# A change to a kernel

A Trainium2 kernel in Tile. Each change is traced through the code before it is run; then its result is given, and at the end why.

## The inputs

From the reference program:

~~~python
D_MODEL = 1024
BATCH = 1
SEQ = 512
DEPTH = 1
CHUNK = 64
CONV_CH = D_MODEL
CONV_WIDTH = 31
SG_WIDTH = D_MODEL
SG_HEADS = 8
SG_HEAD_DIM = SG_WIDTH // SG_HEADS
SG_BLOCK = 128
N_GROUPS = 4
EXPERTS_PER_GROUP = 8
N_EXPERTS = N_GROUPS * EXPERTS_PER_GROUP
TOP_K = 2
D_EXPERT = D_MODEL // 2
EXPERT_BLOCK = 256
IN_COLS = 2 * CONV_CH + 2 * SG_WIDTH + 2 * D_MODEL
EPS = 1e-6
N_HEADS_A = 8
HEAD_DIM_A = 64
N_IDX_HEADS = 16
IDX_DIM = 64
TOPK_MAX = 256
N_HEADS_B = 8
QK_NOPE_DIM = 64
QK_ROPE_DIM = 32
V_DIM_B = 64
Q_LORA = 384
KV_LORA = 256
D_MIX = N_HEADS_A * HEAD_DIM_A + N_HEADS_B * V_DIM_B
D_FF = 2816
ROPE_THETA = 10000.0
Q_BLOCK = 128
PROJ_SIZES = (
    N_HEADS_A * HEAD_DIM_A,
    HEAD_DIM_A,
    HEAD_DIM_A,
    N_IDX_HEADS * IDX_DIM,
    IDX_DIM,
    N_IDX_HEADS,
    Q_LORA,
    KV_LORA,
    QK_ROPE_DIM,
)
D_PROJ = sum(PROJ_SIZES)
_drawn_inputs = setup_inputs
def setup_inputs(seed=0):
    out = dict(first_inputs(seed))
    for name, value in second_inputs(seed + 1).items():
        if name != "x":
            out[name + "_2"] = value
    return out
def setup_inputs(seed=0):
    import zlib
    import numpy as np
    out = dict(_drawn_inputs(seed))
    spreads = {}
    factors = {'conv_ln_g': 2.897,
     'sg_ln_g': 3.708,
     'sg_ln_b': 3.307,
     'b_sg': 4.55,
     'b_router_group': 3.818,
     'b_router_expert': 4.312,
     'g_q_lat_2': 5.801,
     'g_kv_lat_2': 3.269,
     'g_ffn2_2': 3.158}
    for name, (base, spread) in spreads.items():
        noise = np.random.default_rng([zlib.crc32(name.encode()), seed]).standard_normal(out[name].shape)
        drawn = base * np.exp(spread * noise) if base else spread * noise
        out[name] = __import__('jax').numpy.asarray(drawn.astype(out[name].dtype))
    for name, factor in factors.items():
        out[name] = (out[name] * factor).astype(out[name].dtype)
    return out
~~~

## The kernel

This version passes the check below. Parts that the changes do not touch are left out, as marked.

~~~python
import math
from contextlib import ExitStack
import concourse.bass as bass
import concourse.tile as tile
from concourse import mybir
F32 = mybir.dt.float32
F32R = mybir.dt.float32r
I32 = mybir.dt.int32
AF = mybir.ActivationFunctionType
ALU = mybir.AluOpType
AX = mybir.AxisListType.X
DRAM = bass.MemoryType.DRAM
PSUM = bass.MemoryType.PSUM
T, D = 512, 1024
NT = T // 128
ND = D // 128
NE, NG, EG, DE = 32, 4, 8, 512
FF = 2816
NF = FF // 128
CW = 31
EPS = 1e-6
BIG = 1.0e30
TAKEN = -3.0e38
TOPK = 128
CONV_LATER = 2000
FFN_FIRST = 2
VLN_LATER = 150
LN_AT = (1, 4, 5)
OUT_AT = (2, 5, 8, 11)
MOE_LOADS, MOE_FIRST = 12, 16
MOE_MORE = {3: 20, 5: 24, 7: 26}
LAST = 2
EVERY = 1
AHEAD = 2
RAW = 2
SP_LAG = 4
EARLY = 100
NI, HA, HB = 16, 8, 8
IDX_SCALE = (NI * 64) ** -0.5
OOB = 1 << 20
VECS = [("norm_mix_g", 8), ("b_in", 48), ("conv_b", 8), ("conv_ln_g", 8), ("conv_ln_b", 8),
        ("b_conv_out", 8), ("b_sg_out", 8), ("b_out", 8), ("norm_ffn_g", 8), ("sg_ln_g", 8), ("sg_ln_b", 8), ("norm_final_g", 8),
        ("g_ffn1_2", 8), ("g_mix_2", 8), ("g_ffn2_2", 8), ("g_final_2", 8), ("g_q_lat_2", 3),
        ("g_kv_lat_2", 2), ("conv_w", 8 * CW)]
VOFF, _o = {}, 0
for _n, _w in VECS:
    VOFF[_n] = _o
    _o += _w
NV = _o
C_ID, C_U, C_IE, C_ID32, C_ID4, C_TOK, C_SLOT, NC_ = 0, 128, 256, 288, 320, 324, 328, 456
class Blocks:
    def __init__(self, tiles, n, w=512):
        self.tiles, self.n, self.w, self.per = tiles, n, w, 2048 // w
    def __getitem__(self, k):
        t, j = divmod(k, self.per)
        return self.tiles[t][:, j * self.w:(j + 1) * self.w]
class Stream:
    def __init__(self, net, items, loads, ahead):
        self.net, self.items, self.loads, self.ahead = net, items, loads, ahead
        self.raw, self.q, self.nl, self.ns, self.at = {}, [], 0, 0, 0
    def load(self, n):
        while self.nl < min(n, len(self.items)):
            key, fetch, _ = self.items[self.nl]
            if key not in self.raw:
                self.raw[key] = fetch()
            self.nl += 1
    def split(self, n):
        while self.ns < min(n, len(self.items)):
            self.load(self.ns + 1)
            key, _, view = self.items[self.ns]
            self.q.append(self.net.wtile(view(self.raw[key])))
            self.ns += 1
    def __next__(self):
        self.at += 1
        self.load(self.at + self.loads)
        self.split(self.at + self.ahead)
        return self.q.pop(0)
class Net:
    def __init__(self, tc, ctx, A, out):
        self.tc, self.nc, self.A, self.out, self.ctx = tc, tc.nc, A, out, ctx
        nc = self.nc
        ec = ctx.enter_context
        self.const = ec(tc.tile_pool(name="const", bufs=1))
        self.p8 = ec(tc.tile_pool(name="p8", bufs=16))
        self.p4 = ec(tc.tile_pool(name="p4", bufs=4))
        self.p2 = ec(tc.tile_pool(name="p2", bufs=5))
        self.wp = ec(tc.tile_pool(name="wp", bufs=3))
        self.sm = ec(tc.tile_pool(name="sm", bufs=2))
        self.pp = ec(tc.tile_pool(name="pp", bufs=8, space=PSUM))
        self.dr = ec(tc.tile_pool(name="dr", bufs=1, space=DRAM))
        c = self.const
        self.x = c.tile([128, ND, T], F32, name="x")
        self.vec = c.tile([128, NV], F32, name="vec")
        nc.scalar.dma_start(self.vec, A["vec"])
        self.cc = c.tile([128, NC_], F32, name="cc")
        nc.scalar.dma_start(self.cc, A["cc"])
        self.ident = self.cc[:, C_ID:C_ID + 128]
        self.ones = c.tile([128, 128], F32, name="ones")
        nc.vector.memset(self.ones, 1.0)
        self.table = self.dr.tile([T * NE, 4], I32, name="table")
        self.hrow = self.dr.tile([T, D], F32, name="hrow")
        self.yrow = self.dr.tile([2 * T, D], F32, name="yrow")
        self.pay = c.tile([128, NT, 2, 4], I32, name="pay")
        self.nsplit, self.every = 0, 1 << 30
        self.g12 = c.tile([128, ND], F32, name="g12")
        o1, o2 = VOFF["norm_final_g"], VOFF["g_ffn1_2"]
        nc.vector.tensor_tensor(self.g12, self.vec[:, o1:o1 + ND], self.vec[:, o2:o2 + ND], op=ALU.mult)
    def load_x(self):
        for k in range(ND):
            self.nc.sync.dma_start(self.x[:, k, :], self.A["x"][:, k, :])
    def v(self, name, k):
        o = VOFF[name] + k
        return self.vec[:, o:o + 1]
    def t8(self, shape, dt=F32):
        return self.p8.tile(shape, dt, name="t8", tag="t8")
    def t4(self, shape, dt=F32):
        return self.p4.tile(shape, dt, name="t4", tag="t4")
    def t2(self, n=512, dt=F32):
        return self.p2.tile([128, n], dt, name="t2", tag="t2")
    def s(self, name, shape, dt=F32, bufs=None):
        return self.sm.tile(shape, dt, name=name, tag=name, bufs=bufs)
    def keep(self, name, shape, dt=F32):
        return self.ph.tile(shape, dt, name=name, tag=name, bufs=1)
    def phase(self):
        return self.tc.tile_pool(name="ph", bufs=1)
    def ps(self):
        return self.pp.tile([128, 512], F32, name="ps", tag="ps")
    def blocks(self, n, dt=F32, w=512):
        return Blocks([self.t8([128, 2048], dt) for _ in range(-(-n * w // 2048))], n, w)
    def hilo(self, hi, lo, src):
        nc = self.nc
        nc.scalar.copy(hi, src)
        nc.vector.tensor_tensor(lo, src, hi.bitcast(F32), op=ALU.subtract)
    def half(self, hi, lo, src, g):
        a = self.nc.scalar.mul(hi, src, g)
        b = self.nc.vector.scalar_tensor_tensor(lo, src, g, hi.bitcast(F32), op0=ALU.mult, op1=ALU.subtract)
        return a, b
    def square(self, acc, src, first, scale=1.0):
        t = acc if first else self.t2()
        self.nc.scalar.activation(t, src, AF.Square, scale=scale)
        if not first:
            self.nc.vector.tensor_tensor(acc, acc, t, op=ALU.add)
    def wtile(self, view):
        shape = list(view.shape)
        wh = self.wp.tile(shape, F32R, name="wh", tag="wh")
        wl = self.wp.tile(shape, F32R, name="wl", tag="wl")
        self.nc.scalar.copy(wh, view)
        self.nsplit += 1
        eng = self.nc.gpsimd if self.nsplit % self.every == 0 else self.nc.vector
        eng.tensor_tensor(wl, view, wh.bitcast(F32), op=ALU.subtract)
        return wh, wl
    def stream(self, items, loads=4, ahead=2):
        return Stream(self, items, loads, ahead)
    def load8(self, src):
        def f():
            r = self.t8(list(src.shape))
            self.nc.sync.dma_start(r, src)
            return r
        return f
    def load4(self, src):
        def f():
            r = self.t4(list(src.shape))
            self.nc.sync.dma_start(r, src)
            return r
        return f
    def stat_items(self, name, src, ncol):
        return [((name, m // 2), self.load8(src[m // 2]),
                 (lambda r, h=m % 2: r[:, :, h * 128:h * 128 + 128])) for m in ncol]
    def mm3(self, acc, a, b, first, last):
        mm = self.nc.tensor.matmul
        mm(acc, a[1], b[0], start=first, stop=False)
        mm(acc, a[0], b[1], start=False, stop=False)
        mm(acc, a[0], b[0], start=False, stop=last)
# ... lines 174 to 186 left out
    def colsum(self, *sqs):
        p = self.ps()
        for n, sq in enumerate(sqs):
            for i in range(NT):
                self.nc.tensor.matmul(p[:, 2 * i:2 * i + 2], sq[:, i * 128:i * 128 + 128],
                                      self.ones[:, 0:2], start=n == 0 and i == 0, stop=n == len(sqs) - 1,
                                      skip_group_check=True)
        return p[:, 0:8].rearrange("p (a b) -> p a b", b=2)[:, :, 0]
    def rows(self, r):
        p = self.ps()
        for i in range(NT):
            self.nc.tensor.matmul(p[:, i * 128:i * 128 + 128],
                                  r[:, i:i + 1].to_broadcast([128, 128]), self.ident,
                                  start=True, stop=True)
        return p
    def bcast(self, r, nm):
        o = self.keep(nm, [128, 512])
        self.nc.scalar.copy(o, self.rows(r))
        return o
    def sumsq(self, blocks, n, scale=lambda k: 1.0):
        nc = self.nc
        acc = self.t2()
        for k in range(n):
            self.square(acc, blocks(k), k == 0, scale(k))
        return acc
    def rstd(self, accs, n, nm):
        nc = self.nc
        v = self.s("var", [128, NT])
        nc.vector.tensor_scalar(v, self.colsum(*accs), 1.0 / n, EPS, op0=ALU.mult, op1=ALU.add)
        return self.rsqrt(v, NT, nm)
    def halves(self, g):
        nc = self.nc
        xh, xl = self.blocks(ND, F32R), self.blocks(ND, F32R)
        for k in range(ND):
            self.half(xh[k], xl[k], self.x[:, k, :], g(k))
        return xh, xl
    def rms(self):
        return self.rstd([self.sumsq(lambda k: self.x[:, k, :], ND)], D, "rtok")
    def mixer(self):
        nc, A = self.nc, self.A
        mul, add, sub = ALU.mult, ALU.add, ALU.subtract
        w1 = A["w_in"]
        items = self.stat_items("w1", w1, range(16))
        for c in range(8, 12):
            for h in range(2):
                items.append((("w1", c), self.load8(w1[c]),
                              (lambda r, h=h: r[:, 4 * h:4 * h + 4, :])))
        items += self.stat_items("w1", w1, range(24, 48))
        for nm in ("w_sg_out", "w_conv_out", "w_out"):
# ... lines 236 to 239 left out
        st.load(4)
        g = lambda k: self.v("norm_mix_g", k)
        sq = self.t2()
        rh, rl = self.blocks(ND, F32R), self.blocks(ND, F32R)
        ws = [st.q.pop(0) for _ in range(2)]
        raw = [self.ps() for _ in range(2 * RAW)]
        for k in range(ND):
# ... lines 247 to 249 left out
            for (wh, wl), acc in zip(ws, raw):
                self.mm3(acc, (wh[:, k], wl[:, k]), (rh[k], rl[k]), k == 0, k == ND - 1)
        st.at += 2
        with self.tc.high_priority(offset=EARLY):
            rbc = self.bcast(self.rstd([sq], D, "rtok"), "rbc")
        for acc in raw[2:]:
            wh, wl = next(st)
            for k in range(ND):
                self.mm3(acc, (wh[:, k], wl[:, k]), (rh[k], rl[k]), k == 0, k == ND - 1)
        xh, xl = self.blocks(ND, F32R), self.blocks(ND, F32R)
        for k in range(ND):
            t = self.t2()
            nc.vector.scalar_tensor_tensor(t, self.x[:, k, :], g(k), rbc, op0=mul, op1=mul)
            self.hilo(xh[k], xl[k], t)
        def proj():
            if raw:
                t = self.t2()
                nc.vector.tensor_tensor(t, raw.pop(0), rbc, op=mul)
                return t
            wh, wl = next(st)
            acc = self.ps()
            for k in range(ND):
                self.mm3(acc, (wh[:, k], wl[:, k]), (xh[k], xl[k]), k == 0, k == ND - 1)
            return acc
        y = self.blocks(ND)
        sm = self.keep("ysum", [128, 512])
        for c in range(ND):
# ... lines 277 to 279 left out
            if c % 3 == 0:
                gps = self.t8([128, 3, 544])
                nc.gpsimd.memset(gps[:, :, 0:32], 0.0)
            gp = gps[:, c % 3, :]
# ... lines 284 to 286 left out
            with self.tc.high_priority(offset=-CONV_LATER):
                for j in range(CW):
                    w = self.v("conv_w", c * CW + j)
                    src = gp[:, 2 + j:2 + j + 512]
                    if j == 0:
                        nc.scalar.activation(y[c], src, AF.Identity, bias=self.v("conv_b", c), scale=w)
                    else:
                        nc.vector.scalar_tensor_tensor(y[c], src, w, y[c], op0=mul, op1=add)
                if c == 1:
                    nc.vector.tensor_tensor(sm, y[0], y[1], op=add)
                elif c > 1:
                    nc.vector.tensor_tensor(sm, sm, y[c], op=add)
        brow = self.t8([128, 2, 1024])
        nc.gpsimd.dma_start(brow[:, 0, :], A["b_v"].partition_broadcast(128))
        nc.gpsimd.dma_start(brow[:, 1, :], A["b_sg"].partition_broadcast(128))
        wsg = self.t8([128, 8, 128])
        nc.gpsimd.dma_start(wsg, A["w_sg"])
        nc.gpsimd.memset(wsg[64:128, :, 0:64], 0.0)
        v2 = [self.t8([128, 2, 1024]) for _ in range(2)]
        V = [v2[i // 2][:, i % 2, :] for i in range(NT)]
        for c in range(4):
# ... lines 308 to 320 left out
        with self.tc.high_priority(offset=-VLN_LATER):
# ... lines 322 to 333 left out
        def spatial(h):
            p = self.ps()
            for n in range(NT):
                nc.tensor.matmul(p[:, n * 128:n * 128 + 128], V[n][:, h * 128:h * 128 + 128],
                                 wsg[:, h, :], start=True, stop=True)
            t = self.t2()
            b = sgb[:, h:h + 1, :]
            nc.vector.scalar_tensor_tensor(t.rearrange("p (n q) -> p n q", q=128),
                                           p.rearrange("p (n q) -> p n q", q=128), self.v("sg_ln_g", h),
                                           b.to_broadcast([128, NT, 128]), op0=mul, op1=add)
            nc.vector.tensor_tensor(u[h], u[h], t, op=mul)
            self.hilo(sh[h], sl[h], u[h])
# ... lines 346 to 356 left out
        def proj2(rh, rl):
            wh, wl = next(st)
            acc = self.ps()
            for k in range(ND):
                self.mm3(acc, (wh[:, k], wl[:, k]), (rh[k], rl[k]), k == 0, k == ND - 1)
            return acc
# ... lines 363 to 415 left out
    def slots(self):
        nc = self.nc
        ini = self.t2(T * NE // 128 * 4, I32)
        ini4 = ini.rearrange("p (a c) -> p a c", c=4)
        nc.gpsimd.memset(ini4[:, :, 0:2], OOB)
        nc.gpsimd.memset(ini4[:, :, 2:4], 0)
        nc.gpsimd.dma_start(self.table.rearrange("(p a) c -> p (a c)", p=128), ini)
        tok = self.cc[:, C_TOK:C_TOK + NT].rearrange("p (i o) -> p i o", o=1)
        for j in range(2):
            nc.vector.tensor_copy(self.pay[:, :, j, 0:1], tok)
            nc.vector.tensor_scalar(self.pay[:, :, j, 1:2], tok, float(j * T), None, op0=ALU.add)
    def clear(self, j):
        if j == 0:
            self.zero = self.t4([128, D])
            self.nc.gpsimd.memset(self.zero, 0.0)
        self.tc.keep_in_program_order(self.nc.sync.dma_start(self.yrow[j * 128:j * 128 + 128, :], self.zero))
# ... lines 432 to 438 left out
        def step(k):
            nc.scalar.mul(hT[k], self.x[:, k, :], self.v("norm_ffn_g", k))
            self.square(acc, self.x[:, k, :], k == 0)
            for i in range(NT):
                nc.tensor.matmul(lg[:, i * W:i * W + W], hT[k][:, i * 128:i * 128 + 128], wr[:, k, :],
                                 start=k == 0 and i == 0, stop=k == ND - 1, skip_group_check=True)
        return step
    def weights(self, e, ws):
        items = []
        gv, uv, dv = (w.rearrange("(k p) f -> p k f", p=128) for w in ws)
        for kq in range(4):
            for nm, src in (("g", gv), ("u", uv)):
                h = kq // 2
                items.append(((nm, e, h), self.load8(src[:, 4 * h:4 * h + 4, :]),
                              (lambda r, q=kq % 2: r[:, 2 * q:2 * q + 2, :])))
        for k in range(4):
            items.append((("d", e, k // 2), self.load8(dv[:, 2 * (k // 2):2 * (k // 2) + 2, :]),
                          (lambda r, q=k % 2: r[:, q:q + 1, :])))
        return items[0:8], items[8:12]
    def moe_stream(self):
        A = self.A
        self.W3 = (A["w_gate"], A["w_up"], A["w_down"])
        wi = [self.weights(e, [w[e] for w in self.W3]) for e in range(NE)]
        items = list(wi[0][0])
        for e in range(NE):
            items += (wi[e + 1][0] if e + 1 < NE else []) + wi[e][1]
        self.mst = self.stream(items, loads=MOE_LOADS)
        self.mst.load(MOE_FIRST)
    def moe(self):
        nc, A, tc = self.nc, self.A, self.tc
        mul, add, sub = ALU.mult, ALU.add, ALU.subtract
        br = self.keep("br", [128, NG + NE])
        nc.gpsimd.dma_start(br, A["b_router"].partition_broadcast(128))
        W = NG + NE
# ... lines 473 to 482 left out
        L = self.keep("lg", [128, NT, W])
# ... lines 484 to 487 left out
        def small(nm, w, dt=F32):
            return self.keep(nm, [128, NT, w], dt)
        def col(off, w):
            return self.cc[:, off:off + w].rearrange("p (o w) -> p o w", o=1).to_broadcast([128, NT, w])
        def bc(t, w):
            return t.to_broadcast([128, NT, w])
        def red(nm, src, op):
            o = small(nm, 1)
            nc.vector.tensor_reduce(o, src, axis=AX, op=op)
            return o
        def first(nm, src, mx, w, desc):
            e = small(nm, w)
            nc.vector.tensor_tensor(e, src, bc(mx, w), op=ALU.is_equal)
            nc.vector.tensor_tensor(e, e, col(desc, w), op=mul)
            m = red(nm + "m", e, ALU.max)
            nc.vector.tensor_tensor(e, e, bc(m, w), op=ALU.is_equal)
            return e
        G, E = L[:, :, 0:NG], L[:, :, NG:W]
# ... lines 506 to 521 left out
        O = small("O", NE)
        nc.vector.tensor_tensor(O, o1, o2, op=add)
        P = small("P", NE)
# ... lines 525 to 527 left out
        rk = self.ps()
# ... lines 529 to 573 left out
        NR = T * NE
# ... lines 575 to 600 left out
        def gather(e):
            self.gather(xts[e % 4], tab[:, e, :])
# ... lines 603 to 607 left out
        for e in range(NE):
# ... lines 609 to 614 left out
            if e == NE - 2:
                ys = []
                for i in range(NT):
                    ya = self.t8([128, 2, D])
                    nc.gpsimd.dma_start(ya, yrow.rearrange("(j i p) d -> i p j d", j=2, p=128)[i])
                    ys.append(ya)
# ... lines 621 to 626 left out
            if e < NE - LAST:
                nc.gpsimd.indirect_dma_start(yrow, bass.IndirectOffsetOnAxis(ap=tab[:, e, 1:2], axis=0), y, None,
                                             bounds_check=2 * T - 1, oob_is_err=False)
            else:
                last.append(self.expert_rows(y, tab[:, e, :]))
        self.fst = self.ffn_stream(A["w1_gate"], A["w1_up"], A["w1_down"])
# ... lines 633 to 636 left out
        with tc.For_i(1, nr, 1) as b:
            with tc.For_i(0, NE, 1) as e:
                tb = self.keep("tabx", [128, 4], I32)
                nc.sync.dma_start(tb, trow[bass.ds(b * 128, 128), bass.ds(e * 4, 4)])
                ws = [w[bass.ds(e, 1)].rearrange("o k f -> (o k) f") for w in self.W3]
                st = self.stream(sum(self.weights(0, ws), []))
# ... lines 643 to 645 left out
    def add_rows(self, ys):
        nc = self.nc
        for i, ya in enumerate(ys):
            for h in range(2):
                p = self.ps()
                for k in range(4):
                    nc.tensor.transpose(p[:, k * 128:k * 128 + 128],
                                        ya[:, 0, (4 * h + k) * 128:(4 * h + k) * 128 + 128], self.ident)
                xs = self.x[:, 4 * h:4 * h + 4, i * 128:i * 128 + 128]
                nc.vector.tensor_tensor(xs, xs, p.rearrange("p (k t) -> p k t", t=128), op=ALU.add)
    def expert_rows(self, y, tab):
# ... lines 657 to 663 left out
        for i in range(NT):
            nc.vector.tensor_scalar(sel[:, i * 128:i * 128 + 128], self.cc[:, C_SLOT:C_SLOT + 128],
                                    off[:, i:i + 1], None, op0=ALU.is_equal)
        yT = self.t8([128, 2, D], F32R)
        self.hilo(yT[:, 0], yT[:, 1], y)
        return yT, sel
    def add_experts(self, ys):
        nc = self.nc
        n = 2 * len(ys)
        for k in range(ND):
            p = self.ps()
            for j in range(n):
                yT, sel = ys[j // 2]
                nc.tensor.matmul(p, yT[:, 1 - j % 2, k * 128:k * 128 + 128], sel, start=j == 0, stop=j == n - 1)
            nc.vector.tensor_tensor(self.x[:, k, :], self.x[:, k, :], p, op=ALU.add)
    def gather(self, xt, tab):
        self.nc.gpsimd.indirect_dma_start(xt, None, self.hrow, bass.IndirectOffsetOnAxis(ap=tab[:, 0:1], axis=0),
                                          bounds_check=T - 1, oob_is_err=False)
    def expert_x(self, xt):
        nc = self.nc
        xT = self.t8([128, 2, D], F32R)
        for h in range(2):
            p = self.ps()
            for k in range(4):
                nc.tensor.transpose(p[:, k * 128:k * 128 + 128],
                                    xt[:, (4 * h + k) * 128:(4 * h + k) * 128 + 128], self.ident)
            hs = slice(h * 512, h * 512 + 512)
            self.hilo(xT[:, 0, hs], xT[:, 1, hs], p)
        return xT
    def expert_up(self, st, xT, tab):
# ... lines 694 to 696 left out
        for kq in range(4):
            gw, uw = next(st), next(st)
            for acc, (wh, wl) in ((pg, gw), (pu, uw)):
                for q in range(2):
                    k = 2 * kq + q
                    ks = slice(k * 128, k * 128 + 128)
                    self.mm3(acc, (xT[:, 0, ks], xT[:, 1, ks]), (wh[:, q], wl[:, q]), k == 0, k == ND - 1)
        sg = self.t2()
        nc.scalar.activation(sg, pg, AF.Silu, scale=r)
        a = self.t2()
        self.tc.keep_in_program_order(
            nc.vector.scalar_tensor_tensor(a, pu, r, sg, op0=ALU.mult, op1=ALU.mult))
        return a
    def expert_tr(self, a):
        nc = self.nc
        p = self.ps()
        for k in range(4):
            nc.tensor.transpose(p[:, k * 128:k * 128 + 128], a[:, k * 128:k * 128 + 128], self.ident)
        aT = self.t4([128, 2, 512], F32R)
        self.hilo(aT[:, 0], aT[:, 1], p)
        return aT
    def expert_down(self, st, aT, tab):
        nc = self.nc
        tf = tab.bitcast(F32)
        py = [self.ps(), self.ps()]
        for k in range(4):
            wh, wl = next(st)
            ks = slice(k * 128, k * 128 + 128)
            for h in range(2):
                hs = slice(h * 512, h * 512 + 512)
                self.mm3(py[h], (aT[:, 0, ks], aT[:, 1, ks]), (wh[:, 0, hs], wl[:, 0, hs]), k == 0, k == 3)
        y = self.t4([128, D])
        for h in range(2):
            nc.scalar.mul(y[:, h * 512:h * 512 + 512], py[h], tf[:, 2:3])
        return y
    def rms2(self):
        nc = self.nc
        a1 = self.sumsq(lambda k: self.x[:, k, :], ND)
        a2 = self.sumsq(lambda k: self.x[:, k, :], ND, lambda k: self.v("norm_final_g", k))
        v = self.s("var", [128, NT])
        nc.vector.tensor_scalar(v, self.colsum(a1), 1.0 / D, EPS, op0=ALU.mult, op1=ALU.add)
# ... lines 738 to 745 left out
    def rms2_rows(self, rs):
        rbc = self.bcast(rs[1], "rbc")
        b1 = self.rows(rs[0])
        for k in range(ND):
            xk = self.x[:, k, :]
            self.nc.vector.scalar_tensor_tensor(xk, xk, self.v("norm_final_g", k), b1, op0=ALU.mult, op1=ALU.mult)
        return rbc
    KC = [(0, 8), (8, 8), (16, 6)]
    def ffn_stream(self, wg, wu, wd):
        items = []
        for m in range(NF):
            for nm, w in (("g", wg), ("u", wu)):
                items.append(((nm, m), self.load4(w[m]), (lambda r: r)))
        items += [(("d", m2, j), self.load8(wd[m2][:, k0:k0 + n, :]),
                   (lambda r, h=h: r[:, :, h * 128:h * 128 + 128]))
                  for m2 in range(4) for j, (k0, n) in enumerate(self.KC) for h in range(2)]
        return self.stream(items)
    def ffn(self, st, g, rms, rows):
        nc = self.nc
        mul, add = ALU.mult, ALU.add
# ... lines 766 to 768 left out
        for m in range(NF):
            pairs[m] = []
            for j in range(2):
                wh, wl = next(st)
                acc = self.ps()
                for k in range(ND):
                    self.mm3(acc, (wh[:, k], wl[:, k]), (xh[k], xl[k]), k == 0, k == ND - 1)
                pairs[m].append(acc)
            if m == 1:
                r = rms()
            if m == 2:
                rbc = rows(r)
            for q in (list(pairs) if rbc is not None else []):
                accs = pairs.pop(q)
                if q % 2 == 0:
                    ab.append(self.t8([128, 2, 2, 512], F32R))
                t = self.t2()
                nc.vector.tensor_tensor(t, accs[0], rbc, op=mul)
# ... lines 787 to 789 left out
                nc.vector.tensor_tensor(a, a, t, op=mul)
                self.hilo(ab[q // 2][:, 0, q % 2], ab[q // 2][:, 1, q % 2], a)
        for m2 in range(4):
            accs = [self.ps(), self.ps()]
            for k0, n in self.KC:
                for h in range(2):
                    wh, wl = next(st)
                    for k in range(n):
                        kk = k0 + k
                        t = ab[kk // 2]
                        self.mm3(accs[h], (wh[:, k], wl[:, k]), (t[:, 0, kk % 2], t[:, 1, kk % 2]),
                                 kk == 0, kk == NF - 1)
            for h in range(2):
                xm = self.x[:, 2 * m2 + h, :]
                nc.vector.scalar_tensor_tensor(xm, accs[h], 0.5, xm, op0=mul, op1=add)
    def rope_rows(self, acc, tab, n):
        nc = self.nc
        a, b = self.t2(), self.t2()
        nc.vector.tensor_tensor(a[0:n], acc[0:n], tab[0:n], op=ALU.mult)
        nc.vector.tensor_tensor(b[0:n], acc[n:2 * n], tab[n:2 * n], op=ALU.mult)
        return a, b
    def attention(self):
        nc, A = self.nc, self.A
        mul, add, sub = ALU.mult, ALU.add, ALU.subtract
        def tok_items(nm, w, c):
            return [((nm, c), self.load8(w[c]), (lambda r, h=h: r[:, 4 * h:4 * h + 4, :])) for h in range(2)]
        wf, wqi, wqa = A["w_f"], A["w_qi"], A["w_qa"]
        items = self.stat_items("wf", wf, [0])
# ... lines 818 to 820 left out
        for c in range(2):
            items += tok_items("qa", wqa, c)
        st = self.stream(items)
        self.every = EVERY
        st.split(2)
        xh, xl = self.halves(lambda k: self.v("g_mix_2", k))
        ct = self.t8([128, 4, 512])
        nc.scalar.dma_start(ct[:, 0:3], A["ct"])
        cb = self.keep("cb", [128, 512])
# ... lines 830 to 832 left out
        def proj():
            wh, wl = next(st)
            acc = self.ps()
            for k in range(ND):
                self.mm3(acc, (wh[:, k], wl[:, k]), (xh[k], xl[k]), k == 0, k == ND - 1)
            return acc
        def key(acc):
            a, b = self.rope_rows(acc, ktab, 64)
            r = self.t2()
            nc.vector.tensor_tensor(r[0:64], a[0:64], b[0:64], op=add)
            nc.vector.tensor_tensor(r[64:128], a[0:64], b[0:64], op=add)
            k = self.t4([128, 2, 512], F32R)
            self.hilo(k[:, 0], k[:, 1], r)
            return k
        def project(tiles, n):
            accs = {i: self.ps() for i in tiles}
            for h in range(2):
                wh, wl = next(st)
                for i in tiles:
                    tk = slice(i * 128, i * 128 + 128)
                    for k in range(4):
                        kk = 4 * h + k
                        self.mm3(accs[i][:, 0:n], (xh[kk][:, tk], xl[kk][:, tk]), (wh[:, k], wl[:, k]),
                                 kk == 0, kk == ND - 1)
            return accs
        def rotate(accs):
            m = len(accs)
            tp = [self.ps(), self.ps()]
            q = self.t8([128, 4, m * 128], F32R)
            for j, (i, acc) in enumerate(accs.items()):
                t = self.t2()
                a, b = t[:, 0:256], t[:, 256:512]
                def tab(o):
                    return t3[:, i, 32 * o:32 * o + 32].rearrange("p (o d) -> p o d", o=1)
                c8 = "p (h d) -> p h d"
                c4 = "p (h s d) -> p h s d"
                nc.vector.tensor_tensor(a.rearrange(c8, d=32), acc[:, 0:256].rearrange(c8, d=32),
                                        tab(0).to_broadcast([128, 8, 32]), op=mul)
                a4 = acc[:, 0:256].rearrange(c4, s=2, d=32)
                b4 = b.rearrange(c4, s=2, d=32)
                nc.vector.tensor_tensor(b4[:, :, 0, :], a4[:, :, 1, :], tab(1).to_broadcast([128, 4, 32]), op=mul)
                nc.vector.tensor_tensor(b4[:, :, 1, :], a4[:, :, 0, :], tab(2).to_broadcast([128, 4, 32]), op=mul)
                nc.vector.tensor_tensor(a, a, b, op=add)
                for p in range(2):
                    nc.tensor.transpose(tp[p][:, j * 128:j * 128 + 128], a[:, p * 128:p * 128 + 128], self.ident)
            A, B = slice(0, 64), slice(64, 128)
            for p in range(2):
                for h, (r, o) in enumerate(((A, B), (B, A))):
                    self.hilo(q[r, 2 * p + h], q[o, 2 * p + h], tp[p][r, 0:m * 128])
            return q
        def dots(p, q, h, js, k, e):
            mm = nc.tensor.matmul
            mm(p, q[:, h, js], k[:, 1, 0:e], start=True, stop=False)
            mm(p, q[:, h, js], k[:, 0, 0:e], start=False, stop=True)
        acc = proj()
        later = range(1, NT)
        accs = {0: project(later, 260)}
        rt = self.rms()
        rbc = self.rows(rt)
        ktab, qtab, krt, rkb = (ct[:, j] for j in range(4))
        nc.vector.tensor_tensor(ktab, ktab, rbc, op=mul)
        nc.vector.tensor_tensor(krt, krt, rbc, op=mul)
        for i in range(NT):
            nc.scalar.mul(t3[:, i, :], t3[:, i, :], rt[:, i:i + 1])
        rti = self.keep("rti", [128, NT])
        nc.vector.tensor_scalar(rti, rt, IDX_SCALE, None, op0=mul)
        ki = key(acc)
        wb = self.keep("wb", [128, NT, NI])
        sc = self.t8([128, NT - 1, 512])
        qi = {}
        def rotate_qi(c):
            for i in later:
                nc.scalar.mul(wb[:, i, 4 * c:4 * c + 4], accs[c][i][:, 256:260], rti[:, i:i + 1])
            qi[c] = rotate(accs.pop(c))
        def score_qi(c):
            q = qi.pop(c)
            for h in range(4):
                for i in later:
                    e = 128 * (i + 1)
                    p = self.ps()
                    js = slice((i - 1) * 128, i * 128)
                    dots(p[:, 0:e], q, h, js, ki, e)
                    t = self.t2()
                    nc.scalar.activation(t[:, 0:e], p[:, 0:e], AF.Relu)
                    hh = 4 * c + h
                    prior = cb[:, 512 - e:512] if hh == 0 else sc[:, i - 1, 0:e]
                    nc.vector.scalar_tensor_tensor(sc[:, i - 1, 0:e], t[:, 0:e], wb[:, i, hh:hh + 1], prior,
                                                   op0=mul, op1=add)
        accs[1] = project(later, 260)
        rotate_qi(0)
        accs[2] = project(later, 260)
        rotate_qi(1)
        score_qi(0)
        accs[3] = project(later, 260)
        rotate_qi(2)
        score_qi(1)
        kacc = proj()
        rotate_qi(3)
        score_qi(2)
        ka = key(kacc)
        acc = proj()
        score_qi(3)
        a, b = self.rope_rows(acc, krt, 32)
        nc.vector.tensor_tensor(a[64:128], acc[64:128], krt[64:128], op=mul)
        pe = krt[0:32]
        nc.vector.tensor_tensor(pe, a[0:32], b[0:32], op=add)
        peh, pel = ct[0:32, 0], pe
        nc.scalar.copy(peh.bitcast(F32R), pe)
        nc.vector.tensor_tensor(pel, pe, peh, op=sub)
        def latent(n, gname):
            both = self.blocks(2 * n, F32R) if n == 2 else None
            lh, ll = ([both[0], both[1]], [both[2], both[3]]) if both else (self.blocks(n, F32R), self.blocks(n, F32R))
            ss = self.t2()
            for m in range(n):
                acc = proj()
                g = self.v(gname, m)
                nc.scalar.mul(lh[m], acc, g)
                nc.vector.scalar_tensor_tensor(ll[m], acc, g, lh[m].bitcast(F32), op0=mul, op1=sub)
                if m == 0:
                    nc.scalar.activation(ss, acc, AF.Square)
                else:
                    t = self.t2()
                    nc.scalar.activation(t, acc, AF.Square)
                    nc.vector.tensor_tensor(ss, ss, t, op=add)
            return lh, ll, ss
        def latent_rstd(ss, n, gname):
            v = self.s("var", [128, NT])
            nc.vector.tensor_scalar(v, self.colsum(ss), 1.0 / (128 * n), None, op0=mul)
            nc.vector.tensor_tensor(v, v, rt, op=mul)
            nc.vector.tensor_tensor(v, v, rt, op=mul)
            nc.vector.tensor_scalar(v, v, EPS, None, op0=add)
            r = self.rsqrt(v, NT, "rl" + gname)
            nc.vector.tensor_tensor(r, r, rt, op=mul)
            return r
        lqh, lql, sq = latent(3, "g_q_lat_2")
        Va = self.keep("Va", [128, NT, 64])
        tp = self.ps()
        for i in range(NT):
            nc.tensor.transpose(tp[:, i * 64:i * 64 + 64], a[64:128, i * 128:i * 128 + 128],
                                self.ident[64:128, 64:128])
        nc.scalar.copy(Va.rearrange("p i d -> p (i d)"), tp[:, 0:NT * 64])
        lkh, lkl, sk = latent(2, "g_kv_lat_2")
        rq = latent_rstd(sq, 3, "g_q_lat_2")
        accs[0] = project(range(NT), 256)
        rk = latent_rstd(sk, 2, "g_kv_lat_2")
        nc.vector.tensor_tensor(qtab, qtab, self.rows(rq), op=mul)
        accs[1] = project(range(NT), 256)
        nc.scalar.copy(rkb, self.rows(rk))
        qa = [rotate(accs.pop(c)) for c in range(2)]
        uv = self.t4([128, 2, 512])
        nc.sync.dma_start(uv, A["w_uv"])
        uvh, uvl = self.wtile(uv)
        Vm = self.t8([128, NT, 512])
        for i in range(NT):
            tk = slice(i * 128, i * 128 + 128)
            acc = self.ps()
            for k in range(2):
                self.mm3(acc, (lkh[k][:, tk], lkl[k][:, tk]), (uvh[:, k], uvl[:, k]), k == 0, k == 1)
            nc.scalar.mul(Vm[:, i, :], acc, rk[:, i:i + 1])
        items = []
        for c in range(4):
            items += [(("uk", c), self.load4(A["w_uk"][c]), (lambda r: r))]
            items += [(("uq", c), self.load4(A["w_uq"][c]), (lambda r, h=h: r[:, :, h * 128:h * 128 + 128]))
                      for h in range(2)]
        st2 = self.stream(items)
        mh, ml = {}, {}
        def mix_tile(j):
            if j in mh:
                return mh[j], ml[j]
            t = self.t8([128, 2, 2, 512], F32R)
            for q in range(2):
                mh[j + q], ml[j + q] = t[:, 0, q], t[:, 1, q]
            return mh[j], ml[j]
        kn = {}
        def mla_head(h):
            if h % 2 == 0:
                wh, wl = next(st2)
                acc = self.ps()
                for k in range(2):
                    self.mm3(acc, (wh[:, k], wl[:, k]), (lkh[k], lkl[k]), k == 0, k == 1)
                kn[0] = self.t2()
                nc.vector.tensor_tensor(kn[0], acc, rkb, op=mul)
            qk = self.t8([128, 4, 512], F32R)
            self.hilo(qk[0:64, 2], qk[0:64, 3], kn[0][64 * (h % 2):64 * (h % 2) + 64])
            nc.scalar.copy(qk[64:96, 2], peh)
            nc.scalar.copy(qk[64:96, 3], pel)
            wh, wl = next(st2)
            acc = self.ps()
            for k in range(3):
                self.mm3(acc, (wh[:, k], wl[:, k]), (lqh[k], lql[k]), k == 0, k == 2)
            a, b = self.t2(), self.t2()
            nc.vector.tensor_tensor(a[0:96], acc[0:96], qtab[0:96], op=mul)
            nc.vector.tensor_tensor(b[64:96], acc[96:128], qtab[96:128], op=mul)
            nc.vector.tensor_tensor(a[64:96], a[64:96], b[64:96], op=add)
            self.hilo(qk[0:96, 0], qk[0:96, 1], a[0:96])
            def score(p, i):
                tk = slice(i * 128, i * 128 + 128)
                e = 128 * (i + 1)
                self.mm3(p, (qk[0:96, 0, tk], qk[0:96, 1, tk]), (qk[0:96, 2, 0:e], qk[0:96, 3, 0:e]), True, True)
            return score, lambda s: Vm[:, s, h * 64:h * 64 + 64]
        def choose(r):
            for i in later:
                w = sc[:, i - 1, 0:128 * (i + 1)]
                m8 = self.s("m8_%d" % i, [128, 8])
                nc.vector.max(m8, w)
                nc.vector.match_replace(w, m8, w, TAKEN)
        def dsa_head(h):
            def score(p, i):
                dots(p, qa[h // 4], h % 4, slice(i * 128, i * 128 + 128), ka, 128 * (i + 1))
            return score, lambda s: Va[:, s, :]
        mla = dict(make=mla_head, bias=lambda i: cb[:, 384 - 128 * i:512], scale=96 ** -0.5,
                   out=lambda c: mix_tile(4 + c), copy=nc.scalar.copy)
        dsa = dict(make=dsa_head, bias=lambda i: cb[:, 384:512] if i == 0 else sc[:, i - 1, 0:128 * (i + 1)],
                   scale=64 ** -0.5, out=mix_tile, copy=nc.vector.tensor_copy)
        wo = A["w_o2"]
        ks = ((4, 5, 6, 7), (0, 1, 2, 3))
        items = [(("wo", c, j), self.load4(wo[c][:, ks[j][0]:ks[j][0] + 4, :]), (lambda r: r))
                 for j in range(2) for c in range(4)]
        st3 = self.stream(items)
        def project_out(j, cs):
            ws = [next(st3) for c in cs]
            accs = [self.ps() for m in range(2 * len(cs))]
            for n, k in enumerate(ks[j]):
                for m, acc in enumerate(accs):
                    (wh, wl), o = ws[m // 2], slice(m % 2 * 128, m % 2 * 128 + 128)
                    self.mm3(acc, (wh[:, n, o], wl[:, n, o]), (mh[k], ml[k]), n == 0, n == 3)
            for m, acc in enumerate(accs):
                xm = self.x[:, 2 * cs[0] + m, :]
                nc.vector.tensor_tensor(xm, acc, xm, op=add)
        self.every = 1 << 30
        self.heads(mla)
        for r in range(TOPK // 8):
            choose(r)
            if r in OUT_AT:
                project_out(0, [OUT_AT.index(r)])
        for i in later:
            w = sc[:, i - 1, 0:128 * (i + 1)]
            nc.vector.tensor_scalar(w, w, TAKEN, -BIG, op0=ALU.not_equal, op1=mul)
        self.heads(dsa)
        project_out(1, (0, 1))
        project_out(1, (2, 3))
    PO = [0, 128, 384, 768]
    SO = [0, 512, 896, 1152]
    def head_scores(self, score, bias, scale, rs):
# ... lines 1077 to 1079 left out
        P = self.t8([128, 1280])
# ... lines 1081 to 1083 left out
        def part(i):
            return P[:, self.PO[i]:self.PO[i] + 128 * (i + 1)]
        for i in range(NT):
# ... lines 1087 to 1089 left out
            nc.vector.tensor_tensor_reduce(part(i), p, bias(i), 1.0, -3.0e38, op0=ALU.add,
                                           op1=ALU.max, accum_out=mx[:, i:i + 1])
        nc.vector.tensor_scalar(nm, mx, -scale, None, op0=ALU.mult)
        for i in range(NT):
            nc.scalar.activation(part(i), part(i), AF.Exp, bias=nm[:, i:i + 1], scale=scale,
                                 accum_out=su[:, i:i + 1])
        nc.vector.reciprocal(rs, su)
        return P
    def head_transpose(self, P, copy):
        nc = self.nc
        tb = [self.ps() for _ in range(3)]
        tw = [(0, 0), (1, 0), (2, 0), (1, 384)]
        for s in range(NT):
            b, o = tw[s]
            for i in range(s, NT):
                nc.tensor.transpose(tb[b][:, o + (i - s) * 128:o + (i - s) * 128 + 128],
                                    P[:, self.PO[i] + s * 128:self.PO[i] + s * 128 + 128], self.ident)
        copy(P[:, 0:512], tb[0])
        nc.scalar.copy(P[:, 512:896], tb[1][:, 0:384])
        nc.scalar.copy(P[:, 896:1152], tb[2][:, 0:256])
        nc.scalar.copy(P[:, 1152:1280], tb[1][:, 384:512])
    def pair_values(self, PT, V, rs, oh, ol):
        acc = self.ps()
        r = self.ps()
        for s in range(NT):
            for h in range(2):
                self.nc.tensor.matmul(acc[64 * h:64 * h + 64, s * 128:512], V[h](s),
                                      PT[h][:, self.SO[s]:self.SO[s] + 512 - s * 128],
                                      start=s == 0, stop=s == NT - 1, skip_group_check=True)
        for i in range(NT):
            for h in range(2):
                self.nc.tensor.matmul(r[64 * h:64 * h + 64, i * 128:i * 128 + 128],
                                      rs[:, h, i:i + 1].to_broadcast([128, 64]), self.ident,
                                      start=True, stop=True)
        o = self.t2()
        self.nc.scalar.copy(o, r)
        self.nc.vector.tensor_tensor(o, acc, o, op=ALU.mult)
        self.hilo(oh, ol, o)
    def heads(self, kind, lag=2):
        P, V, S, R = {}, {}, {}, {}
        for h in range(-1, 8 + lag):
            if h + 1 < 8:
                S[h + 1], V[h + 1] = kind["make"](h + 1)
            if 0 <= h < 8:
                if h % 2 == 0:
                    R[h // 2] = self.s("rsu", [128, 2, NT], bufs=3)
                P[h] = self.head_scores(S[h], kind["bias"], kind["scale"], R[h // 2][:, h % 2, :])
            g = h - lag
            if g >= 0:
                self.head_transpose(P[g], kind["copy"])
                if g % 2 == 1:
                    self.pair_values([P[g - 1], P[g]], [V[g - 1], V[g]], R[g // 2], *kind["out"](g // 2))
    def finish(self):
        nc = self.nc
        last = self.t2()
        accs = [self.sumsq(lambda k: self.x[:, k, :], ND - 1), last]
        self.square(last, self.x[:, ND - 1, :], True)
        rbc = self.rows(self.rstd(accs, D, "rtok"))
        for k in range(ND):
            o = self.t2()
            nc.vector.scalar_tensor_tensor(o, self.x[:, k, :], self.v("g_final_2", k), rbc,
                                           op0=ALU.mult, op1=ALU.mult)
            nc.sync.dma_start(self.out[k * 128:k * 128 + 128, :], o)
    def dump(self):
        for k in range(ND):
            self.nc.sync.dma_start(self.out[k * 128:k * 128 + 128, :], self.x[:, k, :])
def layout(inputs):
    import numpy as np
    g = {k: np.asarray(v) for k, v in inputs.items()}
    g = {k: (v[0] if k not in ("norm_final_g", "g_final_2") else v) for k, v in g.items()}
    def chunks(w, n):
        K, M = w.shape
        return np.ascontiguousarray(w.reshape(K // 128, 128, M // n, n).transpose(2, 1, 0, 3))
    def cols(v):
        return v.reshape(-1, 128).T
    A = {}
    A["x"] = np.ascontiguousarray(g["x"].T.reshape(ND, 128, T).transpose(1, 0, 2))
    vec = [(g[n].reshape(CW, ND, 128).transpose(2, 1, 0).reshape(128, -1) if n == "conv_w" else cols(g[n]))
           for n, _ in VECS]
    A["vec"] = np.ascontiguousarray(np.concatenate(vec, axis=1))
# ... lines 1170 to 1186 left out
        A[n] = chunks(g[n], 256)
# ... lines 1188 to 1195 left out
    w = g["w_in_2"]
    qa, ka, va, qi, ki, wi, cq, ckv, kr = np.split(w, np.cumsum([512, 64, 64, 1024, 64, 16, 384, 256]), axis=1)
    def swap(m):
        h = m.shape[1] // 2
        return np.concatenate([m[:, h:], m[:, :h]], axis=1)
    A["w_f"] = chunks(np.concatenate([ki, swap(ki), ka, swap(ka), kr, swap(kr), va, cq, ckv], axis=1), 256)
    A["w_qi"] = chunks(np.concatenate([m for j in range(4) for m in
                                       (qi[:, 256 * j:256 * j + 256], wi[:, 4 * j:4 * j + 4])], axis=1), 260)
    A["w_qa"] = chunks(qa, 256)
    uq = g["w_uq_2"].reshape(384, HB, 96)
    A["w_uq"] = chunks(np.concatenate([m for h in range(HB) for m in
                                       (uq[:, h], swap(uq[:, h, 64:]))], axis=1), 256)
    ukv = g["w_ukv_2"].reshape(256, HB, 128)
    A["w_uk"] = chunks(ukv[:, :, 0:64].reshape(256, 512), 128)
    A["w_uv"] = chunks(ukv[:, :, 64:128].reshape(256, 512), 512)[0]
    A["w_o2"] = chunks(g["w_out_2"], 256)
    pos = np.arange(T, dtype=np.float32)
    def rope(dim):
        inv = np.float32(10000.0) ** (-np.arange(0, dim, 2, dtype=np.float32) / np.float32(dim))
        ang = pos[:, None] * inv[None, :]
        return np.cos(ang), np.sin(ang)
# ... lines 1217 to 1228 left out
def program(tc, ctx, A, out):
    n = Net(tc, ctx, A, out)
    def ffn2():
        n.ffn(n.ffn_stream(A["w2_gate"], A["w2_up"], A["w2_down"]), lambda k: n.v("g_ffn2_2", k),
              n.rms, lambda r: n.bcast(r, "rbc"))
    def ffn1():
        n.ffn(n.fst, lambda k: n.g12[:, k:k + 1], n.rms2, n.rms2_rows)
    for f in (n.mixer, n.moe, ffn1, n.attention, ffn2, n.finish):
        with n.phase() as n.ph:
            f()
def kernel(**inputs):
# ... lines 1240 to 1244 left out
    A = {k[3:]: nc.dram_tensor(k, v.shape, mybir.dt.from_np(v.dtype), kind="ExternalInput").ap()
         for k, v in arrays.items()}
    out = nc.dram_tensor("out_0", (D, T), F32, kind="ExternalOutput").ap()
# ... lines 1248 to 1252 left out
~~~

## The check

Each version is built for the chip and then run in the instruction-level simulator with its race detector on. The run must end, and the outputs must be finite and agree with the reference within bounds. A version can fail by a data race, a semaphore race, a deadlock, NaN or inf, wrong values, a read of memory that it has not written, or a refusal by the build. The simulator fills memory that was never written with NaN and refuses most reads of bytes that still belong to an earlier tile. Tile gives a tile its slot at its first write; tiles of one tag take their slots in the order in which the code first writes them, while other ready work may be reordered; a deadlock over slots is found when the kernel is built.

## Change 1, to the kernel above

~~~diff
--- before.py
+++ after.py
@@ -31,6 +31,7 @@
 MOE_MORE = {3: 20, 5: 24, 7: 26}
 LAST = 2
 EVERY = 1
+MLA_ACT = 1
 AHEAD = 2
 RAW = 2
 SP_LAG = 4
@@ -978,17 +979,9 @@
         nc.vector.tensor_tensor(qtab, qtab, self.rows(rq), op=mul)
         accs[1] = project(range(NT), 256)
         nc.scalar.copy(rkb, self.rows(rk))
-        qa = [rotate(accs.pop(c)) for c in range(2)]
         uv = self.t4([128, 2, 512])
         nc.sync.dma_start(uv, A["w_uv"])
         uvh, uvl = self.wtile(uv)
-        Vm = self.t8([128, NT, 512])
-        for i in range(NT):
-            tk = slice(i * 128, i * 128 + 128)
-            acc = self.ps()
-            for k in range(2):
-                self.mm3(acc, (lkh[k][:, tk], lkl[k][:, tk]), (uvh[:, k], uvl[:, k]), k == 0, k == 1)
-            nc.scalar.mul(Vm[:, i, :], acc, rk[:, i:i + 1])
         items = []
         for c in range(4):
             items += [(("uk", c), self.load4(A["w_uk"][c]), (lambda r: r))]
@@ -1004,6 +997,10 @@
                 mh[j + q], ml[j + q] = t[:, 0, q], t[:, 1, q]
             return mh[j], ml[j]
         kn = {}
+        kk2 = self.t8([128, 2, 2, 512], F32R)
+        for b in range(2):
+            nc.scalar.copy(kk2[64:96, b, 0], peh)
+            nc.scalar.copy(kk2[64:96, b, 1], pel)
         def mla_head(h):
             if h % 2 == 0:
                 wh, wl = next(st2)
@@ -1012,10 +1009,9 @@
                     self.mm3(acc, (wh[:, k], wl[:, k]), (lkh[k], lkl[k]), k == 0, k == 1)
                 kn[0] = self.t2()
                 nc.vector.tensor_tensor(kn[0], acc, rkb, op=mul)
-            qk = self.t8([128, 4, 512], F32R)
-            self.hilo(qk[0:64, 2], qk[0:64, 3], kn[0][64 * (h % 2):64 * (h % 2) + 64])
-            nc.scalar.copy(qk[64:96, 2], peh)
-            nc.scalar.copy(qk[64:96, 3], pel)
+            qk = self.t8([128, 2, 512], F32R)
+            kb = kk2[:, h % 2]
+            self.hilo(kb[0:64, 0], kb[0:64, 1], kn[0][64 * (h % 2):64 * (h % 2) + 64])
             wh, wl = next(st2)
             acc = self.ps()
             for k in range(3):
@@ -1028,8 +1024,17 @@
             def score(p, i):
                 tk = slice(i * 128, i * 128 + 128)
                 e = 128 * (i + 1)
-                self.mm3(p, (qk[0:96, 0, tk], qk[0:96, 1, tk]), (qk[0:96, 2, 0:e], qk[0:96, 3, 0:e]), True, True)
+                self.mm3(p, (qk[0:96, 0, tk], qk[0:96, 1, tk]), (kb[0:96, 0, 0:e], kb[0:96, 1, 0:e]), True, True)
             return score, lambda s: Vm[:, s, h * 64:h * 64 + 64]
+        made = [mla_head(0)]
+        qa = [rotate(accs.pop(c)) for c in range(2)]
+        Vm = self.t8([128, NT, 512])
+        for i in range(NT):
+            tk = slice(i * 128, i * 128 + 128)
+            acc = self.ps()
+            for k in range(2):
+                self.mm3(acc, (lkh[k][:, tk], lkl[k][:, tk]), (uvh[:, k], uvl[:, k]), k == 0, k == 1)
+            nc.scalar.mul(Vm[:, i, :], acc, rk[:, i:i + 1])
         def choose(r):
             for i in later:
                 w = sc[:, i - 1, 0:128 * (i + 1)]
@@ -1041,9 +1046,10 @@
                 dots(p, qa[h // 4], h % 4, slice(i * 128, i * 128 + 128), ka, 128 * (i + 1))
             return score, lambda s: Va[:, s, :]
         mla = dict(make=mla_head, bias=lambda i: cb[:, 384 - 128 * i:512], scale=96 ** -0.5,
-                   out=lambda c: mix_tile(4 + c), copy=nc.scalar.copy)
+                   out=lambda c: mix_tile(4 + c), copy=nc.scalar.copy if MLA_ACT else nc.vector.tensor_copy,
+                   made=made)
         dsa = dict(make=dsa_head, bias=lambda i: cb[:, 384:512] if i == 0 else sc[:, i - 1, 0:128 * (i + 1)],
-                   scale=64 ** -0.5, out=mix_tile, copy=nc.vector.tensor_copy)
+                   scale=64 ** -0.5, out=mix_tile, copy=nc.vector.tensor_copy, made=[])
         wo = A["w_o2"]
         ks = ((4, 5, 6, 7), (0, 1, 2, 3))
         items = [(("wo", c, j), self.load4(wo[c][:, ks[j][0]:ks[j][0] + 4, :]), (lambda r: r))
@@ -1129,7 +1135,7 @@
         P, V, S, R = {}, {}, {}, {}
         for h in range(-1, 8 + lag):
             if h + 1 < 8:
-                S[h + 1], V[h + 1] = kind["make"](h + 1)
+                S[h + 1], V[h + 1] = kind["made"].pop() if kind["made"] else kind["make"](h + 1)
             if 0 <= h < 8:
                 if h % 2 == 0:
                     R[h // 2] = self.s("rsu", [128, 2, NT], bufs=3)
~~~

### Trace

**Step 1. The hunks.**
- Hunk 1 adds the constant `MLA_ACT = 1`.
- Hunk 2 removes the `qa` rotation and the `Vm` block from before the `uv` load and from after it. It touches tags t8, t2 and ps.
- Hunk 3 adds `kk2`, a t8 tile [128, 2, 2, 512] F32R, and four ScalarE copies of `peh`/`pel` into partitions 64:96.
- Hunk 4 shrinks `qk` to [128, 2, 512]. The key halves go to `kb = kk2[:, h % 2]`, and the per-head rope copies go.
- Hunk 5 makes `score` read `kb`. `mla_head(0)` is called early, and `qa` and `Vm` follow it.
- Hunk 6 adds a `made` list to both dicts and chooses `copy` by `MLA_ACT`.
- Hunk 7 makes `heads` pop from `made` before calling `make`.

**Step 2. PSUM slots.** The pool is `tc.tile_pool(name="pp", bufs=8, space=PSUM)`, and every `ps()` has tag "ps". So there are 8 slots of one bank each. `project` does `accs = {i: self.ps() for i in tiles}`, which is four tiles for `range(NT)`.

The code order before the moved lines is:
- `accs[0] = project(range(NT), 256)` takes 4 slots, held until `rotate` reads them.
- `rk = latent_rstd(...)` takes one slot through `colsum` and frees it after `tensor_scalar`. The count peaks at 5 and returns to 4.
- `self.rows(rq)` takes one slot and frees it after the `qtab` multiply.
- `accs[1] = project(range(NT), 256)` takes 4 more, making 8.
- `nc.scalar.copy(rkb, self.rows(rk))` asks for a ninth.

**Step 3. A count that disagrees with the passing code.** Nine tiles against `bufs=8` already stand in the passing version. How did the ninth get a slot? Tiles of one tag are first written in code order, so `rows(rk)` comes after all four tiles of `accs[1]`. A slot frees only when one of the eight has had all its reads. The readers are in `rotate`: `nc.vector.tensor_tensor(a.rearrange(c8, d=32), acc[:, 0:256]...` and the two `b4` lines. These read `acc` and `t3` and write `t = self.t2()`. They need no PSUM slot, since `tp[p]` gets its slot only at the transpose.

In the old code the t2 tiles of `rotate` were the next t2 tiles written. These VectorE instructions were therefore ready work and could run ahead of `rows(rk)`. They freed `accs[0][0]`, then further tiles as t2 slots allowed, and `rows(rk)`, `tp[0]` and `tp[1]` took the freed banks. The old version thus depended on `rotate`'s first t2 write having no predecessor that needs PSUM.

**Step 4. The new t2 order.** `made = [mla_head(0)]` now stands before `qa = [rotate(accs.pop(c)) ...]`. With h = 0 the t2 first writes in code order are:
1. `kn[0]`, by `nc.vector.tensor_tensor(kn[0], acc, rkb, op=mul)`.
2. `a`, by `tensor_tensor(a[0:96], acc[0:96], qtab[0:96])`.
3. `b`, by `tensor_tensor(b[64:96], acc[96:128], ...)`.
4. `t` of `rotate`, for j = 0.

Can item 4 be written first? All four come from `self.p2.tile(..., tag="t2")`, and tiles of one tag are first written in code order, so `t` follows `kn[0]`. Free t2 slots (`bufs=5`) do not change that.

**Step 5. Following the wait.**
- `kn[0]` reads `rkb` and `acc`.
- `rkb` is written by the ScalarE copy of `self.rows(rk)`, the ninth ps tile.
- `acc = self.ps()` in `mla_head` is the tenth ps tile, and the query `acc` is the eleventh.
- The ninth needs one of the eight `accs` tiles released.
- Each `accs` tile is read only in `rotate`, by instructions that write `t`. For j = 0 the first reader is the first write of `t` itself.
- That write follows `kn[0]` by step 4.

The chain closes on itself: `rows(rk)` waits for a slot, the slot waits for `t`, `t` waits for `kn[0]`, and `kn[0]` waits for `rkb` from `rows(rk)`.

Does any other line release an `accs` tile? `rotate_qi` has `nc.scalar.mul(wb..., accs[c][i][:, 256:260], ...)`, but it belongs to the earlier indexer projections, which are already popped. Can the ninth tile take a slot before `accs[1]` fills? The order within tag "ps" forbids it. No schedule escapes the cycle, and a deadlock over slots is found when the kernel is built.

**Step 6. `kk2` writes before reads.** `score` reads `kb[0:96, 0]` and `kb[0:96, 1]`. Partitions 0:64 come from `self.hilo(kb[0:64, 0], kb[0:64, 1], ...)`, and partitions 64:96 come from the four copies for b = 0 and 1. Partitions 96:128 are never read. `peh` and `pel` live in `ct` and are written before this point, by `nc.scalar.copy(peh.bitcast(F32R), pe)` and the subtraction. `peh` is `ct[0:32, 0]`, while `rkb` is `ct[:, 3]`, so the two do not overlap. The copies are ScalarE SBUF to SBUF. The tile takes 2·2·512·4 = 8192 bytes per partition, the size of the t8 slot.

**Step 7. Two key buffers.** Is a buffer overwritten before its scores are traced?
- Trip h = -1 pops head 0, which uses buffer 0. The list is then empty.
- Trip h = 0 makes head 1 (buffer 1), then scores head 0.
- Trip h = 1 makes head 2 (buffer 0, after head 0 was scored), then scores head 1.
- Trip h = 6 makes head 7 (buffer 1, head 5 scored in trip 5), then scores head 6.
- Trip h = 7 scores head 7.

Each overwrite is traced after the reads of the previous user, and Tile tracks write-after-read on the tile. The body of `head_scores` is partly left out. `kn[0]` made for head 0 is read again for head 1 at partitions 64:128, so it holds one t2 slot across `rotate`, leaving four.

**Step 8. Remaining names.** `Vm` is bound after `mla_head(0)` returns, but the lambda `Vm[:, s, h * 64:h * 64 + 64]` is first called in `pair_values`, later. The stream `st2` keeps its order of uk, uq, uq. `dsa` has `made=[]`, which falls through to `make`. `MLA_ACT = 1` selects `nc.scalar.copy`, the earlier engine. `uvh` and `uvl` now hold one of the three wh/wl slots across `mla_head(0)`, so the `st2` tiles rotate through two until `Vm` is done. The first two `st2` tiles serve head 0, so its matmuls have their weights. The t8 pool gains one long-lived tile. Its total cannot be formed from the printed lines.

**Step 9. Weighing.** The data paths of `kk2`, `made` and `Vm` close in steps 6 to 8. The cycle of step 5 rests on `bufs=8`, the two four-tile projections and the first-write order of tags "ps" and "t2". It holds on every schedule and is met at build time, before any simulation. The forecast is a deadlock over PSUM slots.

Verdict before the run: it deadlocks (chance of passing: 7 in 100).

### Result

The version deadlocked.

~~~text
DeadlockException: Deadlock detected!
Tile t4_13348 (needed by I-13349, InstDMACopy from kernel.py::164) is waiting for a slot of tag 't4' (without tag= or offset=, a tile's tag is its name) of pool 'p4' (bufs=4); all of that tag's slots are held by t4_12612, t4_13183, t4_13185, t4_13187.
Tile ps_13164 (needed by I-13165, InstMatmult from kernel.py::199) is waiting for a slot of tag 'ps' (without tag= or offset=, a tile's tag is its name) of pool 'pp' (bufs=8); all of that tag's slots are held by ps_12929, ps_12930, ps_12931, ps_12932, ps_13064, ps_13065, ps_13066, ps_13067.
Tile wh_13197 (needed by I-13199, InstTensorCopy from kernel.py::148) is waiting for a slot of tag 'wh' (without tag= or offset=, a tile's tag is its name) of pool 'wp' (bufs=3); all of that tag's slots are held by wh_13172, wh_13189, wh_13193.
If the tiles on a line above must be live at the same time, raise bufs= for their tag or give some of them another tag.
  line 1254, in kernel: with tile.TileContext(nc) as tc, ExitStack() as ctx:
~~~

## Trying a fix

Step 5 of the trace found it: ps_13164 is the tile of `rows(rk)`, and the eight holders are `accs[0]` and `accs[1]`. The blocked `wh_13197` and `t4_13348` belong to streams stalled behind the same cycle. One rotation must precede `mla_head(0)` to release four banks.

~~~diff
--- before.py
+++ after.py
@@ -1027,6 +1027,7 @@
                 self.mm3(p, (qk[0:96, 0, tk], qk[0:96, 1, tk]), (kb[0:96, 0, 0:e], kb[0:96, 1, 0:e]), True, True)
             return score, lambda s: Vm[:, s, h * 64:h * 64 + 64]
+        qa = [rotate(accs.pop(0))]
         made = [mla_head(0)]
-        qa = [rotate(accs.pop(c)) for c in range(2)]
+        qa.append(rotate(accs.pop(1)))
         Vm = self.t8([128, NT, 512])
         for i in range(NT):
~~~

The first rotation's t2 tiles again precede `kn[0]`, so its reads can free the four `accs[0]` banks for `rows(rk)`, the two `tp` tiles and head 0. Head 0 then takes the three weight slots in turn beside `uvh`; `kn[0]` leaves four t2 slots for the second rotation. The lasting `kk2` is the main risk: a t8 count gives about 15 of 16 at the fullest trip, likely enough given the left-out lines. Chance of passing: 85 in 100.

The patched version passed the check.

The run confirms that one rotation ahead of head 0 suffices; the patched version was not run on a chip. The patch cures the fault and gives up head 0's place before the first rotation. "takes the three weight slots in turn beside `uvh`" is false: `uvh` holds one, so two remain. The count of 15 t8 tiles guessed at left-out lines. The run does not show that a rotation "must precede" head 0: a tag of its own for `rotate`'s `t` might also do; not run. The blocked `wh_13197` and `t4_13348` belong to one stream, `st2`, not to several.

## Why change 1 failed

The deciding rule comes from the check's statement: tiles of one tag are first written in code order. Before the change, `rotate`'s `t` was the next t2 tile and needed no PSUM slot, so its reads could free a bank for the ninth request. The limit itself is real: the Trainium skill, "PSUM — Partial Sum Buffer", gives eight banks per partition.

On a chip. The build stops while the instructions are being ordered, so no program exists and nothing reaches a chip.

The trace in hindsight. The forecast was right. Step 5 decided it, on the count of step 2 and the t2 order of step 4.

Step 6's "the size of the t8 slot" for 8192 bytes is likely false. A `w_qi` chunk through `load8` takes 8·260·4 = 8320 bytes, though that call is in left-out lines. The cycle is unaffected.

Step 2 rested on the left-out `rsqrt` keeping no ps tile, and the holders listed agree. Step 8 missed that the first `next(st2)` splits three tiles, which with `uvh` makes four for `bufs=3`, the likely source of the wh wait. The patched version kept `kk2` and passed, so the t8 total that step 8 left open was enough there. No second fault showed.

To carry over. When a block is moved ahead of the only readers of tiles that fill all of a tag's slots, list the first writes per tag in the new code order. Check that those readers do not now follow a same-tag write that itself waits on the full pool.
